# A change to a kernel

A Trainium2 kernel in Tile. Each change is traced through the code before it is run; then its result is given, and at the end why.

## The inputs

From the reference program:

~~~python
D_MODEL = 1024
BATCH = 1
SEQ = 1024
DEPTH = 2
GRID_W = 64
CTX_LEN = 256
HEAD_DIM = 64
N_GROUPS = 4
GROUP_W = D_MODEL // N_GROUPS
HEADS_A = GROUP_W // HEAD_DIM
KV_A = HEADS_A // 2
HEADS_B = GROUP_W // HEAD_DIM
KV_B = HEADS_B // 2
D_HYENA = GROUP_W
D_FNET = GROUP_W
FNET_GROUP_DIM = 64
FNET_GROUPS = D_FNET // FNET_GROUP_DIM
WINDOW = 128
BLOCK = 128
ROPE_THETA = 10000.0
HYENA_BANDS = 8
HYENA_EMB = 2 * HYENA_BANDS + 1
HYENA_HIDDEN = 64
HYENA_FAST_DECAY = 0.3
HYENA_SLOW_DECAY = 1.5
HYENA_TARGET = 1e-2
D_FF = ((8 * D_MODEL // 3 + 63) // 64) * 64
PROJ_SIZES = (HEADS_A * HEAD_DIM, KV_A * HEAD_DIM, KV_A * HEAD_DIM,
              HEADS_B * HEAD_DIM, KV_B * HEAD_DIM, KV_B * HEAD_DIM,
              3 * D_HYENA, D_FNET)
D_PROJ = sum(PROJ_SIZES)
DEEPNORM_ALPHA = (2 * DEPTH) ** 0.25
DEEPNORM_BETA = (8 * DEPTH) ** -0.25
LN_EPS = 1e-6
NEG_INF = -1e30
kernel_name = "hybrid_dit_parallel_groups"
~~~

The reference program's inputs, by name, type and shape:

~~~text
x: float32 [1, 1024, 1024]
c: float32 [1, 1024]
ctx: float32 [1, 256, 1024]
c_ctx: float32 [1024]
w_ada: float32 [2, 1024, 6144]
b_ada: float32 [2, 6144]
w_in: float32 [2, 1024, 2048]
sink_a: float32 [2, 4]
q_norm_g: float32 [2, 64]
k_norm_g: float32 [2, 64]
hy_conv_w: float32 [2, 3, 768]
hy_conv_b: float32 [2, 768]
hy_f_w1: float32 [2, 17, 64]
hy_f_b1: float32 [2, 64]
hy_f_freq: float32 [2, 64]
hy_f_w2: float32 [2, 64, 64]
hy_f_b2: float32 [2, 64]
hy_f_w3: float32 [2, 64, 512]
hy_skip: float32 [2, 256]
fnet_w: float32 [2, 256, 256]
fnet_b: float32 [2, 256]
out_norm_g: float32 [2, 1024]
w_out: float32 [2, 1024, 1024]
b_out: float32 [2, 1024]
ln1_g: float32 [2, 1024]
ln1_b: float32 [2, 1024]
ffn_w_up: float32 [2, 1024, 5504]
ffn_b_up: float32 [2, 5504]
ffn_conv_w: float32 [2, 3, 5504]
ffn_conv_b: float32 [2, 5504]
ffn_w_down: float32 [2, 2752, 1024]
ffn_b_down: float32 [2, 1024]
ln2_g: float32 [2, 1024]
ln2_b: float32 [2, 1024]
~~~

## The kernel

This version passes the check below. Parts that the changes do not touch are left out, as marked.

~~~python
import math
from contextlib import ExitStack
import numpy as np
import concourse.bass as bass
import concourse.bass_isa as bass_isa
import concourse.tile as tile
from concourse import mybir
from concourse._compat import with_exitstack
FT = mybir.dt.float32
FR = mybir.dt.float32r
F16 = mybir.dt.float16
BF = mybir.dt.bfloat16
I32 = mybir.dt.int32
AF = mybir.ActivationFunctionType
OP = mybir.AluOpType
AX = mybir.AxisListType
PSUM = bass.MemoryType.PSUM
# ... lines 18 to 24 left out
DFF = 2752
# ... lines 26 to 28 left out
GRP = 3
LAG = 1
TICKS = (3, 3, 1, 1)
RING = 8
DEPTH = 6
FS = (0, 8, 4, 2, 6, 1, 7, 3, 5)
NS = (0, 4, 2, 6, 1, 5, 3, 7)
FM = (2, 2)
# ... lines 37 to 42 stand in the diff
W0 = 7
E4 = "dve"
def bcast(ap, n=128):
    return bass.AP(tensor=ap.tensor, offset=ap.offset, ap=[[0, n]] + [list(d) for d in ap.ap])
class Kernel:
    def __init__(self, ctx, tc, a, dbg=None, upto=None):
        self.ctx, self.tc, self.nc, self.a = ctx, tc, tc.nc, a
        self.dbg = dbg or {}
        self.upto = upto
    def pool(self, name, es=None, bufs=1, space=None, side=None):
        kw = {} if space is None else {"space": space}
        if side:
            kw["side"] = side
        if space is not DRAM:
            kw["reuse_waits"] = "tile"
        return (es or self.ctx).enter_context(self.tc.tile_pool(name=name, bufs=bufs, **kw))
# ... lines 59 to 61 left out
    def pow2(self, bound, pool, name, least=2.0 ** -60, top=15):
        nc = self.nc
        n = bound.shape[1]
# ... lines 65 to 73 left out
    def most(self, mx, sp, name):
        nc = self.nc
        m = sp.tile([128, 2], FT, name=name + "mo")
        if mx.shape[1] > 1:
# ... lines 78 to 81 left out
    def root(self, sums, sp, name):
        nc = self.nc
        m = sp.tile([128, 3], FT, name=name + "rt")
        if sums.shape[1] > 1:
# ... lines 86 to 91 left out
    def split(self, hi, lo, src, scale, lo_eng="dve"):
        nc = self.nc
        if lo_eng == "pool":
            nc.vector.tensor_scalar(src, src, scale, None, op0=OP.mult)
            nc.scalar.activation(hi, src, AF.Copy)
            nc.gpsimd.tensor_tensor(lo, src, hi, op=OP.subtract)
            return
        nc.scalar.activation(hi, src, AF.Copy, scale=scale)
        nc.vector.scalar_tensor_tensor(lo, src, scale, hi, op0=OP.mult, op1=OP.subtract)
    def consts(self):
# ... lines 102 to 111 left out
        self.magic = p.tile([128, 1], FT, name="magic")
        nc.vector.memset(self.magic, 12582912.0)
        self.dram = self.pool("dram", space=DRAM)
        self.seqs = {0: [("x", 16, 0, 0), ("c", 4, 1024, 16)], 1: [("x", 16, 0, 0)]}
        self.KF = {(l, s): self.dram.tile([128, na // 2 + 1, 512], FT, name=f"KF{s}{l}")
                   for l in range(2) for s, na, _, _ in self.seqs[l]}
        self.xd = [self.dram.tile([L + LC, D], FT, name=f"xd{i}") for i in range(2)]
        self.wr = self.pool("wr", bufs=4)
        self.wp = self.pool("wp", bufs=4)
        self.sides = ("left", "right")
# ... lines 122 to 133 left out
    def raw(self, shape):
        t = self.wr.tile([128, 1024], FT, name="wraw")
        return t if shape is None else t.rearrange("p (a b) -> p a b", b=shape)
    def silu_c(self):
# ... lines 138 to 143 left out
        for r in range(2):
            nc.scalar.activation(self.cs[:, :, r], cr[:, r], AF.Silu)
        self.mod = [p.tile([128, 2, 48], FT, name=f"mod{l}") for l in range(2)]
        self.modd = [self.dram.tile([2, 6 * D], FT, name=f"modd{l}") for l in range(2)]
    def adaln(self, l, groups, sp, pp, tag):
        nc, a = self.nc, self.a
        for g in groups:
            bt = sp.tile([128, 512], FT, name="adb", bufs=1)
            nc.gpsimd.memset(bt, 0.0)
            src = a["b_ada"][l, g * 2048:(g + 1) * 2048].rearrange("(j n) -> j n", j=4)
            for j in range(4):
                for r in range(2):
                    nc.sync.dma_start(bt[32 * j + r:32 * j + r + 1, :], src[j:j + 1, :])
            ps = pp.tile([128, 512], FT, name=tag)
            for kt in range(8):
                for i in range(2):
                    w = self.raw(None)
# ... lines 161 to 166 left out
                yield
            row = self.row = sp.tile([128, 512], FT, name="adr", bufs=1)
            nc.vector.tensor_add(row, ps, bt)
            yield
# ... lines 171 to 173 left out
            pt = pp.tile([128, 4, 128], FT, name=tag)
            for i in range(4):
                nc.tensor.transpose(pt[:, i, :], row[:, i * 128:(i + 1) * 128], self.identf)
            for r in range(2):
                dst = self.mod[l][:, r, g * 16:(g + 1) * 16].rearrange("p (j i) -> p i j", j=4)
                nc.vector.tensor_copy(dst, pt.rearrange("p i (j q) -> p i j q", j=4)[:, :, :, r])
            yield
# ... lines 181 to 193 left out
    def normed(self, xn, xt, sp, eng="dve"):
# ... lines 195 to 197 left out
        if eng == "dve":
            nc.vector.tensor_scalar(xn, xt, mu, r, op0=OP.subtract, op1=OP.mult)
        else:
            nc.scalar.activation(xn, xt, AF.Identity, scale=r, bias=mv[:, 4:5])
    def normed_sums(self, xn, xt, sums, sp, tp):
        nc = self.nc
        mv = sp.tile([128, 5], FT, name="mvs")
        if sums.shape[1] == 2:
# ... lines 206 to 209 left out
        nc.scalar.activation(junk, xt, AF.Square, bias=mv[:, 0:1], accum_out=mv[:, 1:2])
# ... lines 211 to 213 left out
        nc.scalar.activation(xn, xt, AF.Identity, scale=mv[:, 3:4], bias=mv[:, 4:5])
# ... lines 215 to 222 left out
    def h_vectors(self, l, half, first=None):
# ... lines 224 to 228 left out
        if first:
            nc.vector.tensor_scalar(v[:, 0], sc, 1.0, first[0], op0=OP.add, op1=OP.mult)
            self.v = nc.vector.tensor_scalar(v[:, 1], sh, first[0], None, op0=OP.mult).ins
            return (v,) + first[1:]
# ... lines 233 to 239 left out
        S, inv = self.pow2(bb[:, 2:3], sp, "hvp" + i)
# ... lines 241 to 244 left out
    def turned(self, xns, kt, pp, tag, bufs):
        ps = pp.tile([128, 512], FT, name=tag, bufs=bufs)
# ... lines 247 to 249 left out
    def make_h(self, xns, hh, hl, t0, v, r, tp, pp, tag="hps", bufs=2, dve=False, xT=None):
        nc = self.nc
        n = len(xns) * 128
        for kt in range(8):
            ps = self.turned(xns, kt, pp, tag, bufs) if xT is None else xT[:, kt]
            s, b = v[:, 0, r, kt:kt + 1], v[:, 1, r, kt:kt + 1]
            hi = hh[:, kt, t0:t0 + n]
            nc.scalar.activation(hi, ps[:, :n], AF.Identity, scale=s, bias=b)
# ... lines 258 to 260 left out
            else:
                nc.scalar.activation(tmp[:, :n], ps[:, :n], AF.Identity, scale=s, bias=b)
            e = nc.vector if dve and kt % 2 else nc.gpsimd
            e.tensor_tensor(hl[:, kt, t0:t0 + n], tmp[:, :n], hi, op=OP.subtract)
    def begin(self, l):
        self.p1 = ExitStack()
        side = self.sides[0]
# ... lines 268 to 271 left out
    def start(self):
        nc = self.nc
        self.begin(0)
        self.bgp = self.pool("bgp", self.p2, bufs=3, space=PSUM, side=self.sides[1])
        with ExitStack() as es:
# ... lines 277 to 280 left out
            def norm(t, eng):
                xt = tp.tile([128, D], FT, name="xt", bufs=3)
                nc.sync.dma_start(xt, self.src(0, t))
# ... lines 284 to 289 left out
            for kt in range(8):
                nc.scalar.activation(xT[:, kt], self.turned(xns[:4], kt, self.mp, "hps", 2), AF.Copy)
            for i, _ in enumerate(self.adaln(0, (0,), tp, self.bgp, "bg")):
                if i == W0:
                    self.load_in(0, ORDER[0])
                elif i == 8:
                    first = self.h_first()
            self.hv = self.h_vectors(0, 0, first)
# ... lines 298 to 305 left out
    def load_w(self, src, width, p, sp, name, kts=8, act=False):
# ... lines 307 to 309 left out
        else:
            per = 2048 // width
            t = [self.wp.tile([128, 2048], F16, name="w16").rearrange("p (a b) -> p a b", b=width)
                 for _ in range(2 * kts // per)]
            hi, lo = t if len(t) == 2 else (t[0][:, :kts], t[0][:, kts:])
        n = max(1, kts * width // 1024)
        per = kts // n
        mx = sp.tile([128, n], FT, name=name + "mx")
        raws = []
        for i in range(n):
            raw = self.raw(width)
            self.lw = nc.sync.dma_start(raw, src[:, i * per:(i + 1) * per])
            if act:
                self.sumsq(mx[:, i:i + 1], raw, hi[:, i * per:(i + 1) * per])
            else:
                nc.vector.tensor_reduce(mx[:, i:i + 1], raw, axis=AX.XY, op=OP.max, apply_absolute_value=True)
            raws.append(raw)
        m2 = self.root(mx, sp, name) if act else self.most(mx, sp, name)
        S, inv = self.pow2(m2, sp, name + "p")
        for i in range(n):
            s = slice(i * per, (i + 1) * per)
# ... lines 331 to 335 left out
    def run(self, out):
        for l in range(2):
            self.l = l
            self.p2 = ExitStack()
            if l == 0:
                self.start()
            else:
                self.bgp = self.pool("bgp", self.p2, bufs=3, space=PSUM, side=self.sides[1])
# ... lines 344 to 350 left out
    def project(self, l):
        nc, a = self.nc, self.a
        A, B = self.sides
        nt = NT if l == 0 else NX
        self.gain_vectors(l)
        d = self.dram
# ... lines 357 to 365 left out
        with ExitStack() as eu:
            u = self.pool("bgu", eu, side=B).tile([128, nt, 256], FT, name="u")
# ... lines 368 to 371 left out
            self.bg = [self.filter_spectrum(l)]
            ef = es.enter_context(ExitStack())
            cp = self.pool("fmc", ef, side=A)
            tp = self.pool("fmt", ef, bufs=2, side=A)
            pp = self.mp
# ... lines 377 to 459 left out
    def tick(self, n=1):
        while n > 0 and self.bg:
            try:
                next(self.bg[0])
                n -= 1
            except StopIteration:
                self.bg.pop(0)
    def mm3(self, ps, ah, al, bh, bl, ks=range(8)):
# ... lines 468 to 472 left out
    def qkv_chunk(self, l, ch, hh, hl, whi, wlo, sc, zb, tp):
        nc, a = self.nc, self.a
        g, kv = ch // 2, ch % 2
        p, dst, pp = self.cp, self.qkv[g], self.mp
# ... lines 477 to 489 left out
        S, self.asc[ch] = self.pow2(b, p, "s" + i, least=1.0, top=10)
# ... lines 491 to 493 left out
        for t0 in range(0, nq, 4):
# ... lines 495 to 503 left out
            for t in range(t0, t0 + m, 2):
# ... lines 505 to 524 left out
                if t < NX:
                    src = tp.tile([128, 2, 256], FT, name="rope", bufs=1)[:, :, :w]
# ... lines 527 to 537 left out
                else:
                    src = z[:, :, 0:w]
# ... lines 540 to 579 left out
    def attend(self, l):
        nc = self.nc
        A, B = self.sides
        with ExitStack() as es:
            tp = self.pool("atm", es, bufs=2, side=A)
            pt = self.pool("atp", es, space=PSUM, side=A)
            po = self.pool("ato", es, space=PSUM, side=B)
            nt = NT if l == 0 else NX
            self.woe = ExitStack()
            wop = self.pool("wo", self.woe, side=B)
# ... lines 590 to 593 left out
            ap = self.pool("ata", es, side=B)
            ada = [self.adaln(y, (g,), ap, po, "ada") for y, g in ((0, 1), (0, 2), (1, 0), (1, 1), (1, 2))]
            wo = [self.load_wo(l, i, wop) for i in range(2)]
            self.bg = [ada[0], wo[0], ada[1], wo[1]] + ada[2:] if l == 0 else wo
            self.att_main(l, tp, pt, po)
    def att_main(self, l, tp, pt, pq):
# ... lines 600 to 605 left out
        def unit(ch, kv):
            s, d = {}, self.qkv[ch]
            for n, shape in (("qT", [128, 2, nq * 128]), ("kT", [128, NT * 128]), ("k2", [128, NT * 128]),
                             ("qlT", [128, 2, nq * 128]), ("ql", [128, 2, nq, 66]), ("vh", [128, NT, 65]),
                             ("vl", [128, NT, 64])):
                s[n] = tp.tile(shape, F16, name=n)
            hs = slice(2 * kv, 2 * kv + 2)
# ... lines 613 to 620 left out
            s["es"] = tp.tile([128, nq, 2], FT, name="es")
            return s
        def top(ch, h):
# ... lines 624 to 630 left out
            yield
            for t in range(nq):
# ... lines 633 to 639 left out
                for i, (k0, k1) in enumerate(parts):
# ... lines 641 to 650 left out
                    yield
# ... lines 652 to 655 left out
            nc.vector.tensor_scalar(m[:, 1], m[:, 0], al[:, 2:3], None, op0=OP.subtract)
# ... lines 657 to 659 left out
            if ch == 0:
# ... lines 661 to 663 left out
                nc.scalar.activation(s["es"][:, :, j], m[:, 0], AF.Exp, scale=al[:, 0:1])
            yield
            for t0, n in tgroups:
# ... lines 667 to 669 left out
                nc.scalar.activation(qlT[0:66, j, t0 * 128:(t0 + n) * 128], ps[:66, :n].rearrange("p a b -> p (a b)"),
                                     AF.Copy)
# ... lines 672 to 678 left out
        def scores(ch, h, b0, i, k, q0, q1):
# ... lines 680 to 683 left out
            c = slice((q0 - b0) * 128, (q1 - b0) * 128)
            masks = [(b, m) for b, m in ((k - 1, 1), (k + 1, 0)) if q0 <= b < q1] if ch == 0 and k < NX else []
            kb = slice(k * 128, (k + 1) * 128)
            qs = slice(q0 * 128, q1 * 128)
# ... lines 688 to 695 left out
            nc.scalar.activation(p32, ps[:, c], AF.Exp, scale=self.al[ch][:, 0:1])
            if i % 3 == 1:
                nc.scalar.activation(ph[:, c], p32, AF.Copy)
            else:
                nc.vector.tensor_copy(ph[:, c], p32)
            (nc.vector if i % 3 == 2 else nc.gpsimd).tensor_tensor(pl[:, c], p32, ph[:, c], op=OP.subtract)
# ... lines 702 to 712 left out
        def done(po, ch, h, b0, nb):
# ... lines 714 to 716 left out
                nc.vector.tensor_add(d, po[:, :nb, 64], s["es"][:, b0:b0 + nb, h % 2])
# ... lines 718 to 725 left out
            if h == 3:
                to = [self.oT[x][:, 2 * ch:2 * ch + 2, b0 * 128:(b0 + nb) * 128].rearrange("p i (c d) -> p i c d", c=nb)
                      for x in range(2)]
                self.bg.insert(0, self.finish(l, ch, og[ch], b0, nb, tp, pq, "po", to))
                self.tick()
                if (b0, nb) == blocks[-1]:
                    self.dump(f"og{ch}_{l}", og[ch])
        jobs = [(ch, h) for ch in (1, 0) for h in range(4)]
        for _ in top(*jobs[0]):
# ... lines 735 to 745 left out
        for n, (ch, h) in enumerate(jobs):
            ahead = top(*jobs[n + 1]) if n + 1 < len(jobs) else iter(())
            todo = [(b0, nb, keys_of(ch, b0)) for b0, nb in blocks]
            total = sum(len(k) for _, _, k in todo)
            at, steps, most = 0, 0, nq + 2 + NX * (jobs[min(n + 1, 7)][0] + 1)
            for b0, nb, keys in todo:
                blk = [None, ch, h, b0, nb, keys]
                for i, (k, q0, q1) in enumerate(keys):
# ... lines 754 to 759 left out
                    self.tick(TICKS[3])
        drain(0)
        self.tick(1000)
# ... lines 763 to 771 left out
        S, self.oinv = self.pow2(b[:, 1:2], p, f"gnp{l}")
        nc.vector.tensor_scalar(gn, gn, S, None, op0=OP.mult)
        self.gn = gn
    def finish(self, l, g, o, t0, n, tp, pp, tag, to=None):
        nc = self.nc
        ms = tp.tile([128, 2, 4], FT, name="gms", bufs=2)[:, :, :n]
        if True:
            for t in range(n):
                sq = tp.tile([128, 256], FT, name="gsq", bufs=1)
                nc.scalar.activation(sq, o[:, t0 + t], AF.Square, scale=1.0 / 16, accum_out=ms[:, 0, t:t + 1])
# ... lines 782 to 797 left out
        for t in range(n):
            if True:
                nc.scalar.activation(o[:, t0 + t], o[:, t0 + t], AF.Copy, scale=ms[:, 1, t:t + 1])
            else:
                nc.vector.tensor_scalar(o[:, t0 + t], o[:, t0 + t], ms[:, 1, t:t + 1], None, op0=OP.mult)
        yield
        for i in range(2):
            ps = pp.tile([128, 4, 128], FT, name=tag, bufs=3 if tag == "bg" else 2)
# ... lines 806 to 808 left out
            nc.scalar.activation(to[0][:, i], ps[:, :n], AF.Copy, scale=gs)
            nc.vector.scalar_tensor_tensor(to[1][:, i], ps[:, :n], gs, to[0][:, i], op0=OP.mult, op1=OP.subtract)
# ... lines 811 to 813 left out
    def row_bcast(self, pool, src, name):
        t = pool.tile([128, D], FT, name=name)
        self.nc.sync.dma_start(t, bcast(src))
# ... lines 817 to 820 left out
    def load_wo(self, l, i, p):
# ... lines 822 to 826 left out
        yield
    def out_proj(self, l):
        nc, a = self.nc, self.a
        A, B = self.sides
        nt = NT if l == 0 else NX
        self.h2e = ExitStack()
        h2 = self.pool("h2p", self.h2e, side=A)
        with ExitStack() as es:
            self.H2 = [h2.tile([128, 8, nt * 128], F16, name=n) for n in ("h2h", "h2l")]
            cp = self.pool("oc", es, side=A)
            sp = self.pool("os", es, bufs=4, side=A)
            tp = self.pool("ot", es, bufs=2, side=A)
            xp = self.pool("ox", es, bufs=5, side=A)
            op = self.pool("opp", es, bufs=2, space=PSUM, side=A)
            pp = self.pool("oph", es, bufs=2, space=PSUM, side=B)
            lg, lb = self.row_bcast(cp, a["ln1_g"][l], "rlg"), self.row_bcast(cp, a["ln1_b"][l], "rlb")
            v, self.h2inv, _ = self.h_vectors(l, 1)
# ... lines 844 to 846 left out
            def rows_of(r):
                if r not in rows:
                    g, gb = self.row_bcast(cp, self.modd[l][r, 2 * D:3 * D], "rgate"), cp.tile([128, D], FT, name="rgb")
                    bt = self.raw(None)
# ... lines 851 to 857 left out
            def first(t):
                gate, gb = rows_of(int(t >= NX))
                xt = self.raw(None)
                nc.sync.dma_start(xt, self.src(l, t))
                nc.vector.scalar_tensor_tensor(xt, xt, ALPHA, gb, op0=OP.mult, op1=OP.add)
                ps = op.tile([128, 1024], FT, name="ops")
                c = slice(t * 128, (t + 1) * 128)
# ... lines 865 to 877 left out
            def third(t0, n):
                self.make_h([xns[t] for t in range(t0, t0 + n)], *self.H2, t0 * 128, v, int(t0 >= NX), tp, pp, dve=t0 == 4)
            self.staged([8, 9] * (nt > NX) + list(range(NX)), first, second, third)
        self.woe.close()
    def src(self, l, t):
# ... lines 883 to 886 left out
    def ffn(self, l, out):
        nc, a = self.nc, self.a
        A, B = self.sides
        nt = NT if l == 0 else NX
        nn = nt * 128
        hh, hl = self.H2
        groups = [[21]] + [list(range(i, i + GRP)) for i in range(0, 21, GRP)]
        with ExitStack() as es:
            fp = self.pool("fa", es, side=B)
            acc = fp.tile([128, nt, D], FT, name="acc")
            cv = fp.tile([128, 43, 5], FT, name="cv")
            cb = fp.tile([128, 43], FT, name="cb")
            ed = fp.tile([128, 43, 2], FT, name="ed")
            bt = self.row_bcast(fp, a["ffn_b_down"][l], "bt")
            sp = self.pool("fs", es, bufs=4, side=B)
            gp = self.pool("fg", es, bufs=1, side=B)
# ... lines 903 to 909 stand in the diff
            nc.vector.tensor_add(cb, cv[:, :, 0], cv[:, :, 1])
            nc.vector.tensor_add(cb, cb, cv[:, :, 2])
            nc.vector.tensor_mul(cb, cb, cv[:, :, 4])
# ... lines 913 to 919 stand in the diff
                nc.vector.tensor_scalar(ws[:, 0:3], cv[:, col, 0:3], ws[:, 3:4], None, op0=OP.mult)
                parts = [(pp.tile([128, 1024], FT, name="ux"), 0, L)]
                if nt > NX:
                    parts.append((pp.tile([128, 512], FT, name="uc"), L, LC))
                runs = [(ps[:, o:o + min(512, n)], t0 + o, min(512, n)) for ps, t0, n in parts for o in range(0, n, 512)]
                for rs in ([[r] for r in runs[2:] + runs[:2]] if early else [runs]):
                    for kt in range(8):
                        for w, h, first, last in ((whi, hh, kt == 0, False), (whi, hl, False, False),
# ... lines 928 to 934 stand in the diff
                    nc.vector.scalar_tensor_tensor(d[:, 1:], ps[:, :n - 1], ws[:, 0:1], d[:, 1:],
                                                   op0=OP.mult, op1=OP.add)
                    nc.vector.scalar_tensor_tensor(d[:, :n - 1], ps[:, 1:n], ws[:, 2:3], d[:, :n - 1],
                                                   op0=OP.mult, op1=OP.add)
                    e = d[:, 0:n:n - 1]
                    nc.gpsimd.tensor_tensor(e, e, ed[:, col], op=OP.add)
                return u
            def down(t, ps, half, grp, g, w):
                gh, gl = g[int(t >= nh)]
                c = slice(t % nh * 128, t % nh * 128 + 128)
                hc = slice(half * 512, (half + 1) * 512)
# ... lines 946 to 952 left out
                        nc.tensor.matmul(ps, gh[:64, i, c], w[1][:64, i, hc], start=False, stop=e)
            def add(part, gi, grp, g, w, sc):
                for t in range(part * nh, part * nh + nh):
                    for half in range(2):
                        hc = slice(half * 512, (half + 1) * 512)
                        ps = dp.tile([128, 512], FT, name="dps")
                        down(t, ps, half, grp, g, w)
                        nc.vector.scalar_tensor_tensor(acc[:, t, hc], ps, sc, bt[:, hc] if gi == 0 else acc[:, t, hc],
# ... lines 961 to 987 stand in the diff
                self.allmax(m1[:, 1:2], m1[:, 0:1])
                S, ginv = self.pow2(m1[:, 1:2], sp, "gsp")
                nc.vector.tensor_mul(m1[:, 2:3], ginv, w[2])
                if before:
                    add(1, *before)
                g = []
                for part in range(2):
                    gh = gp.tile([128, GRP, nh * 128], F16, name=f"gh{part}")
                    gl = gp.tile([128, GRP, nh * 128], F16, name=f"gl{part}")
                    g.append((gh, gl))
                    for i, j in enumerate(grp):
                        src = gts[i][:, part * nh * 128:(part + 1) * nh * 128]
                        if j < 21:
                            self.split(gh[:, i], gl[:, i], src, S)
                        else:
                            self.split(gh[:64, i], gh[64:, i], src[:64], S[:64])
                if gi == len(groups) - 1:
# ... lines 1005 to 1010 stand in the diff
                self.begin(1)
                self.hv = self.h_vectors(1, 0)
            rp = self.pool("rc", es, side=B)
            tp = self.pool("rt", es, bufs=2, side=B)
            gate = self.gates(l, 5, rp)
            lg, lb = bt, self.row_bcast(rp, a["ln2_b"][l], "rlb")
            nc.sync.dma_start(lg, bcast(a["ln2_g"][l]))
            sums2 = {}
            def first(t):
                r = int(t >= NX)
                x2, sums = acc[:, t], sp.tile([128, 2], FT, name="rsum")
                xt = self.raw(None)
                nc.sync.dma_start(xt, self.xd[0][t * 128:(t + 1) * 128])
                for half in range(2):
                    hc = slice(half * 512, (half + 1) * 512)
                    ps = dp.tile([128, 512], FT, name="dps")
# ... lines 1027 to 1033 left out
            def second(t):
# ... lines 1035 to 1040 left out
                c = slice(t * 128, (t + 1) * 128)
                nc.sync.dma_start(self.xd[1][c] if l == 0 else out[0, c], x2)
                self.dump(f"x2_{l}_{t}", x2)
# ... lines 1044 to 1052 left out
            self.staged([8, 9] * (nt > NX) + list(range(NX)), first, second, third)
    def staged(self, order, first, second, third):
        late = None
        n = len(order)
        for i in range(n + LAG):
            if i < n:
                first(order[i])
# ... lines 1060 to 1069 left out
    def load_wd(self, l, grp, hl_pool, sp):
# ... lines 1071 to 1076 left out
        for i, j in enumerate(grp):
            k = 128 if j < 21 else 64
            raw = self.raw(None)
            for o in range(0, 128, k):
                nc.sync.dma_start(raw[o:o + k], a["w_down"][l, j * 128:j * 128 + k])
            nc.vector.tensor_reduce(mx[:, i:i + 1], raw, axis=AX.X, op=OP.max, apply_absolute_value=True)
            raws.append(raw)
        S, inv = self.pow2(self.most(mx[:, :n], sp, "wd"), sp, "wdp")
        for i, raw in enumerate(raws):
            self.split(hi[:, i], lo[:, i], raw, S)
# ... lines 1087 to 1097 stand in the diff
        w3 = wp.tile([128, 512], FT, name="w3")
        vec = wp.tile([128, 6], FT, name="vec")
        for s in range(2):
            h = slice(64 * s, 64 * s + 64)
            nc.sync.dma_start(w2[h], a["hy_f_w2"][l])
            nc.sync.dma_start(w3[h], a["hy_f_w3"][l])
            nc.sync.dma_start(vec[h, 0:3], a["k_hyvec"][l])
# ... lines 1105 to 1118 stand in the diff
                    nc.sync.dma_start(KN[s][:, i:i + 4], a["k_hydec"][:, d0 + i:d0 + i + 4])
        hids = {s: wp.tile([128, na * 64], FT, name="hid" + s) for s, na, _, _ in self.seqs[l]}
        todo = []
        for s, na, c0, _ in self.seqs[l]:
            for c in range(0, na * 64, 512):
                n = min(512, na * 64 - c)
                z = tp.tile([17, 2, 512], FT, name="z")
                nc.sync.dma_start(z[:, :, :n], a["k_hyz"][:, :, c0 + c:c0 + c + n])
                todo.append((z, hids[s][:, c:c + n], n))
# ... lines 1128 to 1145 stand in the diff
            nc.gpsimd.memset(hz, 0.0)
            nc.vector.tensor_copy(hz[:, 0:1], hid[0:64, 0:1])
            for i in range(na):
                half, j = divmod(i, na // 2)
                h = slice(64 * half, 64 * half + 64)
                ps = pp.tile([128, 512], FT, name="bg")[:, :256]
                nc.tensor.matmul(ps, hid[h, j * 128:(j + 1) * 128], w3[h, half * 256:(half + 1) * 256],
                                 start=True, stop=(i > 0))
                if i == 0:
                    nc.tensor.matmul(ps, hz, w3[0:64, 256:512], start=False, stop=True)
                nc.vector.tensor_mul(KN[s][:, i], ps, KN[s][:, i])
                if i % 2:
                    yield
            nc.vector.tensor_add(KN[s][0:1, 0], KN[s][0:1, 0], sk)
    def filter_spectrum(self, l):
        nc, a = self.nc, self.a
        add, sub = OP.add, OP.subtract
        B = self.sides[1]
        with ExitStack() as es:
# ... lines 1165 to 1180 stand in the diff
                    m = M(i)
                    ps = pp.tile([128, 512], FT, name="bg")
                    self.fwd(V, real, m, tp, ps)
                    kf = tp.tile([128, 512], FT, name="kf", bufs=2)
                    nc.scalar.activation(kf, ps, AF.Copy, scale=(1.0 if real else 2.0) / (128 * na))
                    nc.sync.dma_start(self.KF[l, s][:, c], kf)
                    yield
    def matrices(self, pool, name, src, n, g, bufs):
        m = [None]
        def get(i):
            if i % g == 0:
                k = min(g, n - i)
                m[0] = pool.tile([128, g, 2, 2, 128], FR, name=name, bufs=bufs)
                self.nc.gpsimd.dma_start(m[0][:, :k], src[:, i:i + k])
            return m[0][:, i % g, 0], m[0][:, i % g, 1]
        return get
    def dft16(self, e, o, tp, eng=None):
        nc = self.nc
        r, c1, c3 = math.sqrt(0.5), math.cos(math.pi / 8), math.cos(3 * math.pi / 8)
        add, sub, mul = OP.add, OP.subtract, OP.mult
        tt, st = self.tt, nc.vector.scalar_tensor_tensor
# ... lines 1202 to 1211 left out
        yield 0, V
        V = new()
        tt(V[:, 0], w[:, 0], w[:, 1], sub, eng)
        yield 8, V
# ... lines 1216 to 1218 left out
        yield 4, V
# ... lines 1220 to 1225 left out
        yield 2, V
# ... lines 1227 to 1229 left out
        yield 6, V
# ... lines 1231 to 1245 left out
        for i, (u, v) in enumerate(((1, 7), (3, 5))):
# ... lines 1247 to 1249 left out
            yield u, V
# ... lines 1251 to 1253 left out
            yield v, V
    def rot(self, F, x, y, c1, c3, tp, flip=False):
        nc = self.nc
        t = tp.tile([128, 2, 256], FT, name="rt")
        nc.scalar.activation(t[:, 0], y, AF.Copy, scale=c3)
        nc.vector.scalar_tensor_tensor(F[:, 0], x, c1, t[:, 0], op0=OP.mult, op1=OP.add)
        nc.scalar.activation(t[:, 1], x if flip else y, AF.Copy, scale=c3 if flip else c1)
        if flip:
            nc.vector.scalar_tensor_tensor(F[:, 1], y, c1, t[:, 1], op0=OP.mult, op1=OP.subtract)
        else:
            nc.vector.scalar_tensor_tensor(F[:, 1], x, c3, t[:, 1], op0=OP.mult, op1=OP.subtract)
    def dft4(self, e, o, tp, eng=None):
        for c, op in ((0, OP.add), (2, OP.subtract)):
            V = tp.tile([128, 2, 256], FT, name="V", bufs=2)
            self.tt(V[:, 0], e[:, 0], e[:, 1], op, eng)
            yield c, V
# ... lines 1270 to 1272 left out
        yield 1, V
    def fwd(self, v, real, M, sp, ps, bufs=2):
# ... lines 1275 to 1278 left out
        if real:
            nc.scalar.activation(hi[:, 1], v[:, 0], AF.Copy)
# ... lines 1281 to 1287 left out
        nc.scalar.activation(hi[:, 1:3], v, AF.Copy)
        nc.scalar.activation(hi[:, 0], v[:, 1], AF.Copy, scale=-1.0)
        nc.vector.tensor_sub(lo[:, 1:3], v, hi[:, 1:3].bitcast(FT))
        nc.scalar.activation(lo[:, 0], lo[:, 2].bitcast(FT), AF.Copy, scale=-1.0)
        n = 0
        for i, r in ((0, slice(1, 3)), (1, slice(0, 2))):
# ... lines 1294 to 1306 left out
    def hyena(self, l, oc):
        nc, a = self.nc, self.a
        add, sub, mul = OP.add, OP.subtract, OP.mult
        tt = self.tt
        pp = self.bgp
        with ExitStack() as es:
            tp = self.pool("hyt", es, side=self.sides[1])
            for s, na, _, _ in self.seqs[l]:
# ... lines 1315 to 1318 left out
                def back(i, c, real, ps):
                    T = N(i)
# ... lines 1321 to 1330 left out
                    nc.scalar.activation(hi[:, 0:2], P, AF.Copy)
                    tt(lo[:, 0:2], P, hi[:, 0:2].bitcast(FT), sub)
                    if not real:
                        nc.scalar.activation(hi[:, 2], P[:, 0], AF.Copy, scale=-1.0)
                        nc.scalar.activation(lo[:, 2], lo[:, 0].bitcast(FT), AF.Copy, scale=-1.0)
                    yield
                    qs = pp.tile([128, 2, 256], FT, name="bg")
                    self.inv(hi, lo, real, T, qs.rearrange("p a b -> p (a b)"))
                    n = 1 if real else 2
                    nc.scalar.activation(Q[:, c, :n], qs[:, :n], AF.Copy)
                    yield
# ... lines 1342 to 1344 left out
                for i, (c, V) in enumerate((self.dft16 if na == 16 else self.dft4)(u, u, tp)):
                    real = c in (0, h)
                    m = M(i)
                    ps = pp.tile([128, 2, 256], FT, name="bg")
                    self.fwd(V, real, m, tp, ps.rearrange("p a b -> p (a b)"), VB)
                    yield from late
                    late = back(i, c, real, ps)
                yield from late
# ... lines 1353 to 1361 left out
                while self.x0d is None:
                    yield
# ... lines 1364 to 1369 left out
            for t0 in range(0, NT if l == 0 else NX, 4):
                yield
                yield from self.finish(l, 2, oc, t0, min(4, (NT if l == 0 else NX) - t0), tp, pp, "bg")
    def idft16(self, y, Q, tp, eng=None):
        nc = self.nc
        r, c1, c3 = math.sqrt(0.5), math.cos(math.pi / 8), math.cos(3 * math.pi / 8)
        add, sub, mul = OP.add, OP.subtract, OP.mult
        tt, st = self.tt, nc.vector.scalar_tensor_tensor
        R, I = Q[:, :, 0], Q[:, :, 1]
# ... lines 1379 to 1395 left out
        nc.scalar.activation(x[:, 1], F[:, 0], AF.Copy, scale=r)
        nc.scalar.activation(x[:, 3], F[:, 1], AF.Copy, scale=-r)
# ... lines 1398 to 1431 left out
    def fnet(self, l):
        nc, a = self.nc, self.a
        add, sub, mul = OP.add, OP.subtract, OP.mult
        tt, st = self.tt, nc.vector.scalar_tensor_tensor
        r = math.sqrt(0.5)
        nt = NT if l == 0 else NX
        pp = self.bgp
        with ExitStack() as es:
            wp = self.pool("fnw", es, side=self.sides[1])
            tp = wp
            dc = wp.tile([128, 2, 64], FT, name="dc")
            nc.sync.dma_start(dc, a["k_dft64"])
            fw = wp.tile([128, 2, 256], FT, name="fw")
            nc.sync.dma_start(fw, a["fnet_w"][l].rearrange("(k p) n -> p k n", k=2))
            fb = wp.tile([128, 256], FT, name="fb")
            nc.sync.dma_start(fb, bcast(a["fnet_b"][l]))
            wh = wp.tile([128, 2, 512], FR, name="fwh")
            wl = wp.tile([128, 2, 512], FR, name="fwl")
            for kt in range(2):
                ps = pp.tile([128, 512], FT, name="bg")
                for g in range(2):
                    h = slice(64 * g, 64 * g + 64)
                    for i in range(2):
                        nc.tensor.matmul(ps[h, i * 256:(i + 1) * 256], dc[h, i], fw[h, kt], start=True, stop=True)
                nc.scalar.activation(wh[:, kt], ps, AF.Copy)
                nc.vector.tensor_sub(wl[:, kt], ps, wh[:, kt].bitcast(FT))
            yield
            zfh = wp.tile([128, 2, nt * 128], FR, name="f1")
            zfl = wp.tile([128, 2, nt * 128], FR, name="f2")
            nc.sync.dma_start(zfh.bitcast(FT), self.zfd[0])
            nc.sync.dma_start(zfl.bitcast(FT), self.zfd[1])
            Y = wp.tile([128, nt, 2, 256], FT, name="Y")
            for t in range(nt):
                ps = pp.tile([128, 512], FT, name="bg")
                c = slice(t * 128, (t + 1) * 128)
# ... lines 1467 to 1471 left out
                nc.scalar.activation(Y[:, t].rearrange("p a b -> p (a b)"), ps, AF.Copy)
                if t % 2:
                    yield
            od = wp.tile([128, nt, 256], FT, name="f1")
            O = wp.tile([128, 4, 2, 256], FT, name="f2")
# ... lines 1477 to 1479 left out
            def slot(V, c, t0, na):
# ... lines 1481 to 1486 left out
                nc.scalar.activation(hi, V, AF.Copy)
                tt(lo, V, hi.bitcast(FT), sub, nc.gpsimd)
                MH, ML = m
                yield
                ps = pp.tile([128, 512], FT, name="bg")[:, :256]
# ... lines 1492 to 1497 left out
            if nt > NX:
                for c, op in ((0, add), (1, sub)):
                    V = new()
                    tt(V, Y[:, 8], Y[:, 9], op)
                    yield from slot(V, c, NX, NCT)
            Z = Y[:, 0:8]
            tt(O, Z[:, 0:4], Z[:, 4:8], sub)
            tt(Z[:, 0:4], Z[:, 0:4], Z[:, 4:8], add)
            A, B, X, T = Z[:, 4:6], Z[:, 6:8], Z[:, 0:2], Z[:, 2:4]
            def quad(c0, c2, c4, c6):
                for c, op in ((c0, add), (c4, sub)):
                    V = new()
                    tt(V, A[:, 0], A[:, 1], op, nc.gpsimd)
                    yield from slot(V, c, 0, NX)
# ... lines 1512 to 1549 left out
def host_consts():
# ... lines 1551 to 1557 left out
    row, col = (t // 64).astype(f), (t % 64).astype(f)
# ... lines 1559 to 1591 left out
def host_layout(inp):
# ... lines 1593 to 1608 left out
    up = inp["ffn_w_up"].reshape(2, 8, 128, 2, DFF)
# ... lines 1610 to 1638 left out
~~~

## The check

Each version is built for the chip and then run in the instruction-level simulator with its race detector on. The run must end, and the outputs must be finite and agree with the reference within bounds. A version can fail by a data race, a semaphore race, a deadlock, NaN or inf, wrong values, a read of memory that it has not written, or a refusal by the build. The simulator fills memory that was never written with NaN and refuses most reads of bytes that still belong to an earlier tile. Tile gives a tile its slot at its first write; tiles of one tag take their slots in the order in which the code first writes them, while other ready work may be reordered; a deadlock over slots is found when the kernel is built. The race detector takes semaphore waits and drains, with what follows from them, as order. Queue order serves between TensorE's matmuls and transposes, except in the row-tile case below; on another engine it does not order a compute instruction's write after an earlier compute instruction's read, whatever the distance. It also counts as data races, when nothing orders them, two engines on one PSUM bank and 32-partition quadrant, reads included; two matmuls from different row tiles of one tiling mode into one bank and quadrant; and two Pool instructions in which different Q7 cores both read or both write the same 16 partitions, the cores being counted from each operand's start partition. A wait on an engine's compute instruction covers its earlier compute instructions. Most reads of SBUF or PSUM bytes last written under another tensor's name are refused, padding included.

## Change 1, to the kernel above

~~~diff
--- before.py
+++ after.py
@@ -37,6 +37,7 @@
 HM = (1, 2)
 SM = (2, 2)
 VB = 2
+FA = 1
 GV = (6, 7)
 LV = ()
 ORDER = (6, 5, 4, 7, 2, 3, 0, 1)
@@ -903,7 +904,7 @@
             wd = self.pool("fwd", es, bufs=2, side=B)
             dp = self.pool("fdp", es, bufs=2, space=PSUM, side=B)
             eup = es.enter_context(ExitStack())
-            tp = self.pool("ft", eup, bufs=3, side=A)
+            tp = self.pool("ft", eup, bufs=2, side=A)
             g3 = self.pool("fg3", eup, bufs=4, side=A)
             pp = self.pool("fp", eup, bufs=2, space=PSUM, side=A)
             nc.sync.dma_start(cv, a["k_ffcv"][l])
@@ -913,7 +914,7 @@
             nc.vector.tensor_add(cb, cb, cv[:, :, 3])
             for i in range(2):
                 nc.vector.scalar_tensor_tensor(ed[:, :, i], cv[:, :, 2 * i], -1.0, cv[:, :, 4], op0=OP.mult, op1=OP.mult)
-            def up(col, src, early=False):
+            def up(col, src, pool, early=False):
                 whi, wlo, winv = self.load_w(src, 128, None, sp, "up")
                 ws = sp.tile([128, 4], FT, name="ws")
                 nc.vector.tensor_mul(ws[:, 3:4], winv, self.h2inv)
@@ -928,7 +929,7 @@
                                                   (wlo, hh, False, kt == 7)):
                             for o, t0, n in rs:
                                 nc.tensor.matmul(o, w[:, kt], h[:, kt, t0:t0 + n], start=first, stop=last)
-                u = tp.tile([128, nn], FT, name="u")
+                u = pool.tile([128, nn], FT, name="u")
                 for ps, t0, n in parts:
                     d = u[:, t0:t0 + n]
                     nc.scalar.activation(d, ps[:, :n], AF.Identity, scale=ws[:, 1:2], bias=cb[:, col:col + 1])
@@ -961,27 +962,29 @@
                                                        op0=OP.mult, op1=OP.add)
             nh = nt // 2
             before = None
+            self.bg = [self.filter_ahead(1, self.pool("fha", es, side=B), dp)] if l == 0 else []
             for gi, grp in enumerate(groups):
                 gts = []
                 mx = sp.tile([128, GRP], FT, name="gmx")
                 for i, j in enumerate(grp):
-                    g32 = g3.tile([128, nn], FT, name="g32")
                     k = 128
                     if j < 21:
-                        ua = up(2 * j, a["w_up"][l, j, :, :, 0:128])
-                        ug = up(2 * j + 1, a["w_up"][l, j, :, :, 128:256])
-                        nc.scalar.activation(ua, ua, AF.Silu)
-                        nc.vector.tensor_mul(g32, ua, ug)
+                        g32 = up(2 * j, a["w_up"][l, j, :, :, 0:128], g3)
+                        ug = up(2 * j + 1, a["w_up"][l, j, :, :, 128:256], tp)
+                        nc.scalar.activation(g32, g32, AF.Silu)
+                        nc.vector.tensor_mul(g32, g32, ug)
                     else:
                         k = 64
-                        ua = up(42, a["w_upl"][l], True)
+                        g32 = up(42, a["w_upl"][l], g3, True)
                         ug = tp.tile([128, nn], FT, name="u")
-                        nc.scalar.activation(ug[0:64], ua[64:128], AF.Copy)
-                        nc.scalar.activation(ua[0:64], ua[0:64], AF.Silu)
-                        nc.vector.tensor_mul(g32[0:64], ua[0:64], ug[0:64])
+                        nc.scalar.activation(ug[0:64], g32[64:128], AF.Copy)
+                        nc.scalar.activation(g32[0:64], g32[0:64], AF.Silu)
+                        nc.vector.tensor_mul(g32[0:64], g32[0:64], ug[0:64])
                         nc.vector.memset(mx[:, i:i + 1], 0.0)
                     nc.vector.tensor_reduce(mx[:k, i:i + 1], g32[:k], axis=AX.X, op=OP.max, apply_absolute_value=True)
                     gts.append(g32)
+                    if gi >= FA:
+                        self.tick()
                 w = self.load_wd(l, grp, wd, sp)
                 m1 = sp.tile([128, 3], FT, name="gm1")
                 nc.vector.tensor_reduce(m1[:, 0:1], mx[:, :len(grp)], axis=AX.X, op=OP.max)
@@ -1005,6 +1008,7 @@
                     break
                 before = gi, grp, g, w, m1[:, 2:3]
                 add(0, *before)
+            self.tick(1000)
             eup.close()
             self.h2e.close()
             if l == 0:
@@ -1087,11 +1091,8 @@
         return hi, lo, inv
     def tt(self, out, x, y, op, eng=None):
         (eng or self.nc.vector).tensor_tensor(out, x, y, op=op)
-    def hyena_filter(self, l, KN, es, pp):
+    def filter_weights(self, l, wp):
         nc, a = self.nc, self.a
-        B = self.sides[1]
-        wp = self.pool("hfw", es, side=B)
-        tp = self.pool("hft", es, bufs=2, side=B)
         w1 = wp.tile([17, 64], FT, name="w1")
         nc.sync.dma_start(w1, a["hy_f_w1"][l])
         w2 = wp.tile([128, 64], FT, name="w2")
@@ -1105,14 +1106,67 @@
         nc.vector.tensor_scalar(vec[:, 3:4], vec[:, 2:3], 1.0 / (2 * math.pi), None, op0=OP.mult)
         for b in range(2):
             nc.vector.tensor_mul(vec[:, 4 + b:5 + b], vec[:, b:b + 1], vec[:, 3:4])
-        def sine(ps, dst, b):
-            n = dst.shape[1]
-            x = tp.tile([128, 512], FT, name="sx")[:, :n]
-            m = tp.tile([128, 512], FT, name="sm")[:, :n]
-            nc.scalar.activation(x, ps, AF.Identity, scale=vec[:, 3:4], bias=vec[:, 4 + b:5 + b])
-            nc.scalar.activation(m, x, AF.Identity, bias=self.magic)
-            nc.vector.scalar_tensor_tensor(x, m, 12582912.0, x, op0=OP.subtract, op1=OP.subtract)
-            nc.scalar.activation(dst, x, AF.Sin, scale=-6.283185)
+        sk = wp.tile([1, 256], FT, name="sk")
+        nc.sync.dma_start(sk, a["hy_skip"][l][None])
+        return w1, w2, w3, vec, sk
+    def hidden(self, w, lay, z, hid, ps, x, m):
+        nc = self.nc
+        w1, w2, _, vec, _ = w
+        for i in range(2):
+            h = slice(64 * i, 64 * i + 64)
+            if lay == 0:
+                nc.tensor.matmul(ps[h], w1, z[:, i], start=True, stop=True)
+            else:
+                nc.tensor.matmul(ps[h], w2[h], hid[h], start=True, stop=True)
+        nc.scalar.activation(x, ps, AF.Identity, scale=vec[:, 3:4], bias=vec[:, 4 + lay:5 + lay])
+        nc.scalar.activation(m, x, AF.Identity, bias=self.magic)
+        nc.vector.scalar_tensor_tensor(x, m, 12582912.0, x, op0=OP.subtract, op1=OP.subtract)
+        nc.scalar.activation(hid, x, AF.Sin, scale=-6.283185)
+    def filter_ahead(self, l, wp, dp):
+        nc, a = self.nc, self.a
+        w = self.filter_weights(l, wp)
+        w3, sk = w[2], w[4]
+        hid = wp.tile([128, 1024], FT, name="hid")
+        self.KE = self.dram.tile([128, 2, 8, 256], FT, name=f"KE{l}")
+        for c in (0, 512):
+            z = self.raw(512)[:17]
+            nc.sync.dma_start(z, a["k_hyz"][:, :, c:c + 512])
+            for lay in range(2):
+                t = self.raw(512)
+                self.hidden(w, lay, z, hid[:, c:c + 512], dp.tile([128, 512], FT, name="dps"), t[:, 0], t[:, 1])
+                yield
+        hz = wp.tile([64, 128], FT, name="hz")
+        nc.gpsimd.memset(hz, 0.0)
+        nc.vector.tensor_copy(hz[:, 0:1], hid[0:64, 0:1])
+        for j in range(0, 8, 2):
+            k = self.raw(256).rearrange("p (h q) c -> p h q c", h=2)
+            for h in range(2):
+                nc.sync.dma_start(k[:, h], a["k_hydec"][:, 8 * h + j:8 * h + j + 2])
+            for h in range(2):
+                ps = dp.tile([128, 512], FT, name="dps")
+                r = slice(64 * h, 64 * h + 64)
+                for q in range(2):
+                    o = ps[:, q * 256:(q + 1) * 256]
+                    first = h == 0 and j + q == 0
+                    nc.tensor.matmul(o, hid[r, (j + q) * 128:(j + q + 1) * 128], w3[r, h * 256:(h + 1) * 256],
+                                     start=True, stop=not first)
+                    if first:
+                        nc.tensor.matmul(o, hz, w3[0:64, 256:512], start=False, stop=True)
+                nc.vector.tensor_mul(k[:, h], ps.rearrange("p (q c) -> p q c", q=2), k[:, h])
+            if j == 0:
+                nc.vector.tensor_add(k[0:1, 0, 0], k[0:1, 0, 0], sk)
+            e = self.raw(256).rearrange("p (h q) c -> p h q c", h=2)
+            self.tt(e[:, 0], k[:, 0], k[:, 1], OP.add)
+            self.tt(e[:, 1], k[:, 0], k[:, 1], OP.subtract)
+            nc.sync.dma_start(self.KE[:, :, j:j + 2], e)
+            yield
+    def hyena_filter(self, l, KN, es, pp):
+        nc, a = self.nc, self.a
+        B = self.sides[1]
+        wp = self.pool("hfw", es, side=B)
+        tp = self.pool("hft", es, bufs=2, side=B)
+        w = self.filter_weights(l, wp)
+        w3, sk = w[2], w[4]
         with self.tc.issue_after(self.last):
             for s, na, _, d0 in self.seqs[l]:
                 for i in range(0, na, 4):
@@ -1128,18 +1182,10 @@
                 if len(todo) == 2 or c + n == na * 64:
                     for lay in range(2):
                         for z, hid, n in todo:
-                            ps = pp.tile([128, 512], FT, name="bg")
-                            for i in range(2):
-                                h = slice(64 * i, 64 * i + 64)
-                                if lay == 0:
-                                    nc.tensor.matmul(ps[h, :n], w1, z[:, i, :n], start=True, stop=True)
-                                else:
-                                    nc.tensor.matmul(ps[h, :n], w2[h], hid[h], start=True, stop=True)
-                            sine(ps[:, :n], hid, lay)
+                            x, m = [tp.tile([128, 512], FT, name=q)[:, :n] for q in ("sx", "sm")]
+                            self.hidden(w, lay, z[:, :, :n], hid, pp.tile([128, 512], FT, name="bg")[:, :n], x, m)
                             yield
                     todo = []
-        sk = wp.tile([1, 256], FT, name="sk")
-        nc.sync.dma_start(sk, a["hy_skip"][l][None])
         for s, na, _, _ in self.seqs[l]:
             hid = hids[s]
             hz = wp.tile([64, 128], FT, name="hz" + s)
@@ -1165,16 +1211,22 @@
             pp = self.bgp
             kp = self.pool("flk", es, side=B)
             KN = {s: kp.tile([128, na, 256], FT, name="KN" + s) for s, na, _, _ in self.seqs[l]}
-            with ExitStack() as e2:
-                yield from self.hyena_filter(l, KN, e2, pp)
+            if l == 0:
+                with ExitStack() as e2:
+                    yield from self.hyena_filter(l, KN, e2, pp)
+            else:
+                nc.sync.dma_start(KN["x"].rearrange("p (h j) c -> p h j c", h=2), self.KE)
             tp = self.pool("flt", es, side=B)
             for s, na, _, _ in self.seqs[l]:
                 k = KN[s]
                 self.dump(f"kn{s}_{l}", k)
                 h = na // 2
-                o = tp.tile([128, h, 256], FT, name="o" + s)
-                self.tt(o, k[:, :h], k[:, h:], sub)
-                self.tt(k[:, :h], k[:, :h], k[:, h:], add)
+                if l == 0:
+                    o = tp.tile([128, h, 256], FT, name="o" + s)
+                    self.tt(o, k[:, :h], k[:, h:], sub)
+                    self.tt(k[:, :h], k[:, :h], k[:, h:], add)
+                else:
+                    o = k[:, h:]
                 M = self.matrices(tp, "M", a["k_mf"], h + 1, *FM)
                 for i, (c, V) in enumerate((self.dft16 if na == 16 else self.dft4)(k, o, tp)):
                     real = c in (0, h)
~~~

### Trace

1. Hunks in order.
- `FA = 1`: first group index that ticks.
- Pool `ft` goes from 3 to 2 bufs.
- `up` takes a `pool`, and `u` comes from it.
- `self.bg` gets `filter_ahead(1, pool "fha", dp)` at l == 0. `g32` becomes the `u` tile from `g3` (bufs 4), with Silu and the multiply done in place. One tick per j when gi >= 1.
- `self.tick(1000)` comes before `eup.close()`.
- `filter_weights` and `hidden` are split out, and the `sk` load moves earlier.
- New `filter_ahead` uses `self.raw` (tag `wraw`, 4 slots), PSUM tag `dps` (2 slots), the `fha` tiles and DRAM `KE`.
- `hyena_filter` calls the helpers.
- `filter_spectrum` at l == 1 loads `KN["x"]` from `KE` and skips the add and subtract.

2. Can `g3` slots deadlock? Group [21] takes one `u`; the other groups take three each. The splits of group gi read its g32 tiles inside iteration gi, before the next group's writes are traced, so 4 slots suffice. The first write is now the Identity activation in `up`, whose slot wait is only on those earlier splits. `ft` holds one `ug` per j, freed by `tensor_mul(g32, g32, ug)`, so 2 slots suffice. For j = 21, `ug[0:64]` copies `g32[64:128]` and only rows 0:64 are overwritten. The later `src[:64]` reads those rows.

3. Pool nesting. `fha` opens on side B in `es`, above `fwd`. `eup` holds only side A pools, so `eup.close()` pops side A only. `rc` later opens on B above `fha`, and `es` unwinds in reverse.

4. SBUF space at l == 0 (nn = 1280, 5120 B per tile). `ft` drops from 15360 B to 10240 B, a saving of 5120 B. `g3` stays at 20480 B. `fha` adds w1 256, w2 256, w3 2048, vec 24 (padded to 32), sk 1024, hid 4096 and hz 512, which is 8224 B. The net is about +3100 B during the loop. After `eup.close()` and `h2e.close()` the old scopes are gone, but `fha` remains at +8224 B while `begin(1)`, `rc` and `rt` open. The sizes in `begin` and the other resident pools are left out, so the total cannot be formed.

5. Tick timing. Groups 1 to 7 tick three times each. The generator yields 4 times in the hidden part and 4 times in the tap loop, so ticks 1 to 8 fall in groups 1, 2 and 3 (i = 0, 1). Tick 9 hits StopIteration, pops the generator, and `self.bg` is empty. `tick(1000)` then does nothing.

6. Can `wraw` slots deadlock? `z` is passed to `hidden` on both sides of one yield.
- Tick 1 (c = 0) takes `z` and `t`. `t` is finished once Sin writes `hid`.
- The next j runs two `load_w` calls with width 128, n = max(1, 8·128/1024) = 1, so each holds one raw briefly.
- Tick 2 (lay 1) takes a new `t`, and the matmul reads `hid`, not `z`. So `z` is last read in tick 1.
- `load_wd` holds 3 raws together, and no `filter_ahead` raw has later readers at that point.
- The tap loop holds `k` and `e` inside one tick.
The peak stays at or below 4. In `t`, the first write is `x = t[:, 0]`, and `m` is fully written before it is read.

7. `dps` slots. Each `dps` tile is written and read within one tick, and the `add` tiles are too. `hidden` writes `ps[0:64]` and `ps[64:128]` across all 512 columns before the activation reads `ps`.

8. Row tiles in `hidden`. At lay 0 both matmuls have K = 17 at partition 0, the same row tile, and write different quadrants. At lay 1 `w2[0:64]` writes partitions 0 to 63 and `w2[64:128]` writes 64 to 127: different row tiles, one bank, different quadrants. The check counts only the same bank and quadrant, so this is not a conflict.

9. Row tiles in the tap loop. For h = 0 every matmul into `ps` has operands on partitions 0:64, including `hz` with `w3[0:64, 256:512]`. For h = 1 they sit on 64:128 and go into a fresh `dps` tile. The two tiles of one j are live together and occupy different banks. At the next j, the h = 0 tile may reuse the bank the h = 1 tile had. Its first write waits for that slot's release, which follows the VectorE `tensor_mul` that waited on those matmuls, so semaphore waits order the two row tiles.

10. Written bits with two groups in one bank. At j = 0, h = 0 the sequence is q = 0 with `start=True, stop=False`, then the `hz` matmul with `start=False`, then q = 1 with `start=True`. The Trainium skill, "PSUM — Partial Sum Buffer", states that a first matmul clears the bits of the whole bank but not the data, and that matmuls start and complete in program order. The q = 0 group is closed before q = 1 starts, and columns 0:256 keep their sum. For the other j, both matmuls are single overwrites.

11. Indices against the old code. For na = 16 the old code has i = 8·half + j, and uses `hid[h, j*128:...]`, `w3[h, half*256:...]` and decay row d0 + i, with d0 = 0 for "x". The new code loads rows `8*h + j : +2` and uses `hid` column block j + q ≤ 7 (1024 columns). The skip is added at `k[0:1, 0, 0]`, which is tap block 0, before the sum and difference. `e[:, 0]` is the sum and `e[:, 1]` is first minus second, so `KN[:, :8]` holds the sum and `KN[:, 8:]` holds the difference. That matches `k` and `o = k[:, h:]`.

12. Does `dft16(k, o)` read `k[:, 8:]` as scratch or overwrite it? In the old code that half held dead data, and now it is `o`. `hyena` calls `dft16(u, u, tp)`, which suggests indexing that tolerates aliasing, but the body is left out and nothing printed writes `e[:, 8:]`. The printed `dft4` reads only `e[:, 0]` and `e[:, 1]`.

13. DMA shapes. `raw(256)` is [128, 4, 256] and is viewed as [128, 2, 2, 256], matching `KE[:, :, j:j+2]`. j = 0, 2, 4, 6 covers all 8 blocks, so `KE` is fully written before layer 1 reads it under the same name. `raw(512)[:17]` is [17, 2, 512], fully loaded. Matmuls read only those 17 rows.

14. Operands. `x`, `m`, `k` and `e` inputs all start at partition 0. `sk` and `k[0:1]` also share partition 0. The multiply has one PSUM input. The Pool `memset(hz)` is in SBUF, and Tile orders it against the VectorE copy into column 0. Sin between Silu calls costs table loads at most. In `hyena_filter`, the `sk` load still precedes its use, and the slices `[:, :n]` match the removed lines.

15. Weighing. No printed line shows a fault. The riskiest new access is the pair of `start=True` matmuls into one `dps` bank, which is closed by the `if first:` matmul being issued before q = 1. What stays open is SBUF space with `fha` resident and the unseen body of `dft16`. The forecast is a pass.

Verdict before the run: it passes the check (chance of passing: 77 in 100).

### Result

The version passed the check.

## Why change 1 passed

A near version failed with a data race:

~~~text
PsumBankConflict: PSUM bank conflict (core 0): PE WRITE(dps_11887) and the earlier PE WRITE(dps_11887) both use PSUM bank 6, partitions 0-31, and nothing orders them: the earlier instruction is PE instruction #11080 and engine PE is only synchronized with PE instructions through #10792. PSUM collision: two Tensor Engine matmuls from different row tiles (stationary operands at SBUF partitions 0 and 64, tiling mode 64x128) write the same PSUM bank quadrant (partitions 0-127 and 0-127) without ordering. The PE array runs different row tiles of one tiling mode concurrently; on trn2 this is NRT error 1004 (PSUM_COLLISION) at 4 or more fp32 columns per matmul and silently wrong sums at 1-2 columns [cut]
~~~

From that version to this one:

~~~diff
--- before.py
+++ after.py
@@ -1143,8 +1143,9 @@
             for h in range(2):
                 nc.sync.dma_start(k[:, h], a["k_hydec"][:, 8 * h + j:8 * h + j + 2])
-            for q in range(2):
+            for h in range(2):
                 ps = dp.tile([128, 512], FT, name="dps")
-                for h in range(2):
-                    o, r = ps[:, h * 256:(h + 1) * 256], slice(64 * h, 64 * h + 64)
+                r = slice(64 * h, 64 * h + 64)
+                for q in range(2):
+                    o = ps[:, q * 256:(q + 1) * 256]
                     first = h == 0 and j + q == 0
                     nc.tensor.matmul(o, hid[r, (j + q) * 128:(j + q + 1) * 128], w3[r, h * 256:(h + 1) * 256],
@@ -1152,5 +1153,5 @@
                     if first:
                         nc.tensor.matmul(o, hz, w3[0:64, 256:512], start=False, stop=True)
-                nc.vector.tensor_mul(k[:, :, q], ps.rearrange("p (h c) -> p h c", h=2), k[:, :, q])
+                nc.vector.tensor_mul(k[:, h], ps.rearrange("p (q c) -> p q c", q=2), k[:, h])
             if j == 0:
                 nc.vector.tensor_add(k[0:1, 0, 0], k[0:1, 0, 0], sk)
~~~

The most exposed place is the tap loop of `filter_ahead`. `hid[r, ...]` starts at partition 0 for h = 0 and at 64 for h = 1, so the halves are different row tiles, and each matmul writes all 128 output partitions.

The deciding rule is in the check, the message and the Trainium skill's "PSUM — Partial Sum Buffer": two row tiles of one tiling mode may not write one bank and quadrant unordered, and TensorE queue order does not order them. Message and page agree.

The near version took `ps = dp.tile([128, 512], FT, name="dps")` once per q and looped h inside it with `ps[:, h * 256:(h + 1) * 256]`. Both row tiles wrote one tile, in disjoint columns of one bank. This fits the message: two writes to `dps_11887`, bank 6, stationary operands at partitions 0 and 64, tiling mode 64x128. At 256 columns per matmul the page predicts error 1004 on a chip (not run).

The passing version loops `for h in range(2):` outside the allocation and fixes `r` per tile, so each `dps` tile sees one row tile, the `hz` matmul included. A reused slot waits for the `tensor_mul` that read it. In `hidden` at lay 1 both row tiles share a bank, but `ps[h]` keeps them in different quadrants; at lay 0 there is only one row tile.

The trace in hindsight. The forecast was right. Step 9 decided it: one row tile per `dps` tile, with bank reuse ordered through the `tensor_mul`.

Step 15 named the two `start=True` matmuls as the riskiest access; the near version's run points to step 9's row tiles instead.

Step 9's "live together and occupy different banks" was a guess about slot allocation; had the slot been shared, the same release wait would order the tiles. Step 12 rested on the left-out body of `dft16`, and step 4 could not form its total.

The result settles both open doubts for the build and simulator: `fha` (8224 B) fits, and `o = k[:, h:]` gives values within bounds.

To carry over. Where a change packs several matmul outputs into one PSUM tile, list each matmul's operand start partition and output partitions. Different row tiles of one tiling mode writing the same bank and quadrant need separate tiles, or a wait or an explicit drain between them; disjoint columns do not help.
